# A change to a kernel

A Trainium2 kernel in raw Bass. Each change is traced through the code before it is run; then its result is given, and at the end why.

## The inputs

From the reference program:

~~~python
D_MODEL = 1024
BATCH = 1
SEQ = 256
DEPTH = 2
EPS = 1e-6
ROPE_THETA = 10000.0
D_FF = 2816
CONV_K = 4
BLOCK = 128
D_MIX = 2 * D_MODEL
SSD_WIDTH = D_MIX // 2
SSD_HEAD_DIM = 64
SSD_HEADS = SSD_WIDTH // SSD_HEAD_DIM
SSD_GROUPS = 2
SSD_STATE = 128
SSD_CONV_DIM = SSD_WIDTH + 2 * SSD_GROUPS * SSD_STATE
SSD_CHUNK = 128
ML_WIDTH = D_MIX - SSD_WIDTH
ML_HEADS = 4
ML_V_DIM = ML_WIDTH // ML_HEADS
ML_QK_DIM = ML_V_DIM // 2
ML_CHUNK = 128
HY_SPLITS = (SSD_WIDTH, SSD_CONV_DIM, SSD_HEADS, ML_HEADS * ML_QK_DIM, ML_HEADS * ML_QK_DIM,
             ML_WIDTH, ML_WIDTH, ML_HEADS, ML_HEADS)
HY_IN = sum(HY_SPLITS)
ATT_HEAD_DIM = 64
ATT_HEADS = D_MODEL // ATT_HEAD_DIM
IDX_HEADS = ATT_HEADS // 2
IDX_DIM = ATT_HEAD_DIM
TOPK_MAX = 256
SA_SPLITS = (ATT_HEADS * ATT_HEAD_DIM, ATT_HEAD_DIM, ATT_HEAD_DIM, IDX_HEADS * IDX_DIM, IDX_DIM, IDX_HEADS)
SA_IN = sum(SA_SPLITS)
N_EVEN = (DEPTH + 1) // 2
N_ODD = DEPTH // 2
GRID_W = 64
NA_HEADS = 8
NA_HEAD_DIM = 64
def setup_inputs(seed=0):
    out = dict(first_inputs(seed))
    for name, value in second_inputs(seed + 1).items():
        if name != "x":
            out[name + "_2"] = value
    return out
def setup_inputs(seed=0):
    import zlib
    import numpy as np
    out = dict(_drawn_inputs(seed))
    spreads = {}
    factors = {'hy_conv_b': 2.89,
     'hy_d_skip': 3.611,
     'hy_igate_bias': 64.0,
     'hy_mlstm_norm': 3.438,
     'sa_q_norm': 8.0,
     'sa_k_norm': 8.0,
     'na_q_norm_2': 8.0,
     'na_k_norm_2': 8.0,
     'na_rpb_2': 5.971,
     'gla_gf_up_2': 2.669,
     'gla_gf_bias_2': 22.546,
     'gla_gb_bias_2': 43.04,
     'gla_out_norm_2': 3.886,
     'mla_cq_norm_2': 8.0,
     'mla_ckv_norm_2': 8.0,
     'mla_q_norm_2': 8.0,
     'mla_k_norm_2': 8.0,
     'ffn2_norm_2': 2.696,
     'gla_gb_up_2': 8.0}
    for name, (base, spread) in spreads.items():
        noise = np.random.default_rng([zlib.crc32(name.encode()), seed]).standard_normal(out[name].shape)
        drawn = base * np.exp(spread * noise) if base else spread * noise
        out[name] = __import__('jax').numpy.asarray(drawn.astype(out[name].dtype))
    for name, factor in factors.items():
        out[name] = (out[name] * factor).astype(out[name].dtype)
    return out
~~~

## The kernel

This version passes the check below. Parts that the changes do not touch are left out, as marked.

~~~python
from contextlib import ExitStack
import concourse.bass as bass
import numpy as np
from concourse import mybir
F32 = mybir.dt.float32
F32R = mybir.dt.float32r
BF16 = mybir.dt.bfloat16
I32 = mybir.dt.int32
ALU = mybir.AluOpType
ACT = mybir.ActivationFunctionType
AX = mybir.AxisListType
P = 128
S = 256
TT = S // P
D = 1024
KD = D // P
FF = 2816
DEPTH = 2
EPS = 1e-6
# ... lines 20 to 24 left out
COLS = 256
CHUNKS = FF // COLS
# ... lines 27 to 47 left out
SA_H, SA_IH, SA_D = 16, 8, 64
# ... lines 49 to 51 left out
SA_TILES = (4, 5, 6, 0, 1, 2, 3)
SA_W = [min(COLS, SA_IN - i * COLS) for i in SA_TILES]
# ... lines 54 to 117 left out
    def __call__(self, sem, n=1):
# ... lines 119 to 131 left out
class Thread:
    def __init__(self, e, step):
        self.e, self.step = e, step
        self.see, self.banks, self.piece = Tally(), Banks(), 0
    def link(self, ins):
        ins.then_inc(self.step, 1)
        self.e.wait_ge(self.step, self.see(self.step))
    def done(self, ins, sem):
        ins.then_inc(sem, 1)
        self.e.wait_ge(sem, self.see(sem))
def two_blocks(nc, A, out):
    with ExitStack() as ctx:
        def sb(name, shape, dt=F32, where=ctx):
            return where.enter_context(nc.sbuf_tensor(name, shape, dt))
        def sem(name):
            return ctx.enter_context(nc.semaphore(name))
        xT = sb("xT", [P, KD, S])
# ... lines 149 to 169 left out
        pos_i = sb("pos_i", [P, TT], I32)
# ... lines 171 to 180 left out
        down_rows = silu_gate[:, 1, :].rearrange("p (f s) -> p f s", f=2)
        square_rows = squares[:, :].rearrange("p (b f s) -> p b f s", b=4, f=2)
        stat = sb("stat", [P, 4, 32])
# ... lines 184 to 187 left out
        bank = ctx.enter_context(nc.psum_tensor("bank", [P, 4, 512], F32))
# ... lines 189 to 297 left out
        piece_done = sem("piece_done")
# ... lines 299 to 303 left out
        sa_flip, sa_flipped, sa_value = sem("sa_flip_full"), sem("sa_flipped"), sem("sa_value_full")
        sa_out_hi, sa_out_lo = sem("sa_out_hi"), sem("sa_out_lo")
        sa_mask, sa_diag_made, sa_summed = sem("sa_mask_ready"), sem("sa_diag_made"), sem("sa_index_summed")
# ... lines 307 to 312 stand in the diff
        na_flip, na_flipped, na_value, na_hi, na_lo = (
            sem("na_flip_full"), sem("na_flipped"), sem("na_value_full"), sem("na_out_hi"), sem("na_out_lo"))
        gl_flip, gl_flipped = sem("gl_flip_full"), sem("gl_flip_taken")
# ... lines 316 to 327 left out
        down_low, down_added, first_full, first_ready = (
            sem("down_low_rows"), sem("down_added"), sem("last_pair_first_full"), sem("last_pair_first_ready"))
        x_flipped, last_full, out_ready = sem("x_flipped"), sem("last_rows_full"), sem("out_rows_ready")
        acc_full, acc_taken = sem("acc_full"), sem("acc_taken")
        x_ready, hT_hi, hT_ready = sem("x_ready"), sem("hT_hi"), sem("hT_ready")
        x_squares, sums_ready, sums_full = sem("x_squares"), sem("sums_ready"), sem("sums_full")
# ... lines 334 to 337 left out
        mix_pair_full = sem("mix_out_second_pair_full")
# ... lines 339 to 410 left out
        def next_hi(t):
            t.piece += 1
            split_hi(t, t.piece - 1 + LEAD)
        def next_lo(t):
            t.piece += 1
            split_lo(t, t.piece - 1 + LEAD)
        def through(t):
            return SLOTS + t.piece
# ... lines 419 to 449 left out
        def ffn_sync(t, wg, wu, wd, last=False):
# ... lines 451 to 461 left out
            if last:
# ... lines 463 to 471 left out
        def high_of(banks):
            return banks[:, :, 0:S]
        def low_of(banks):
            return banks[:, :, S:2 * S]
        def down_banks(b):
            return (acc, bank, bank, acc)[b][:, (0, 0, 2, 2)[b]:(2, 2, 4, 4)[b], :]
        def ffn_up(t, c, s, which, between=None, narrow_first=None):
            pe = t.e
            tiles = up_banks(c, which)
# ... lines 481 to 551 left out
        def down_tile(pe, rows_hl, moving, d, first, last, passes=PASSES):
# ... lines 553 to 557 left out
        def ffn_down(t, b, s, k0, k1, split_end):
            pe = t.e
            tiles = down_banks(b)
# ... lines 561 to 572 left out
            if split_end:
                wide(0, True)
                narrow(0, False).then_inc(first_full, 1)
# ... lines 576 to 588 left out
        def ffn_tensor(t, k):
# ... lines 590 to 600 left out
            done = CHUNKS * k
            for c in range(1, CHUNKS):
                for which in range(2):
                    if k == 0 and c == 1 and which == 0:
                        pe.wait_ge(acc_taken, 4 * t.acc_uses)
# ... lines 606 to 608 left out
                    if c == 1 and which == 0:
                        pe.wait_ge(acc_taken, 4 * t.acc_uses)
                    if c == 1 and which == 1:
                        pe.wait_ge(totals_taken, k + 1)
                        if k == 0:
                            pe.wait_ge(up_out, done + 1)
                            flip_gains_tensor(t)
                    if c > 1:
                        pe.wait_ge(up_out if which else gate_out, done + c - 1)
# ... lines 618 to 625 left out
            for b in range(4):
                for j, (k0, k1) in enumerate(DOWN_KS):
# ... lines 628 to 630 left out
                    if b == 0:
                        pe.wait_ge(gated_ready, done + (k1 + 1) // 2)
                    split_end = b == 3 and j == len(DOWN_KS) - 1
                    ffn_down(t, b, s, k0, k1, split_end)
        def last_down_tensor(t, done):
# ... lines 636 to 645 left out
            for h in range(2):
                pe.wait_ge(up_out if h else gate_out, done + CHUNKS - 1)
                for j, (k0, k1) in enumerate(LAST_KS):
                    s = arrived(t)
                    if h == 0:
                        pe.wait_ge(gated_ready, done + (k1 + 1) // 2)
# ... lines 652 to 662 left out
        def x_flip_tensor(t, done):
            pe = t.e
            pe.wait_ge(up_out, done + CHUNKS)
# ... lines 666 to 671 left out
        def ffn_scalar(t, k):
            act = t.e
            p = t.piece
            for c in range(CHUNKS):
# ... lines 676 to 682 left out
                act.activation(low_rows[:, 0, :, :], low_of(up_banks(c, 0)), ACT.Copy).then_inc(gate_low, 1)
# ... lines 684 to 691 left out
                act.activation(low_rows[:, 1, :, :], low_of(up_banks(c, 1)), ACT.Copy).then_inc(up_low, 1)
# ... lines 693 to 707 left out
        def ffn_down_scalar(t, at):
            act = t.e
            def high(k):
                act.activation(hT[:, 0, k, :], xT[:, k, :], ACT.Copy, scale=gain[:, at + k:at + k + 1]).then_inc(hT_hi, 1)
            def low_out(f0, f1):
                act.activation(down_rows[:, f0:f1, :], low_of(down_banks(b))[:, f0:f1, :], ACT.Copy).then_inc(down_low, 1)
            for b in range(4):
                next_hi(t)
                next_hi(t)
                if b < 3:
# ... lines 718 to 720 left out
                    act.wait_ge(x_ready, t.see(x_ready))
                    high(2 * b)
                    high(2 * b + 1)
                else:
                    act.wait_ge(first_ready, t.see(first_ready))
                    high(2 * b)
                    act.wait_ge(x_ready, t.see(x_ready))
                    high(2 * b + 1)
                act.activation(square_rows[:, b, :, :], xT[:, 2 * b:2 * b + 2, :], ACT.Square).then_inc(x_squares, 1)
# ... lines 730 to 764 left out
        def ffn_vector(t, k):
            dve = t.e
            p = t.piece
            for c in range(CHUNKS):
# ... lines 769 to 772 left out
                dve.tensor_tensor(v, high_of(up_banks(c, 0)), low_rows[:, 0, :, :], ALU.add).then_inc(gate_out, 1)
# ... lines 774 to 786 left out
                dve.tensor_tensor(up_rows, high_of(up_banks(c, 1)), low_rows[:, 1, :, :], ALU.add).then_inc(up_out, 1)
# ... lines 788 to 810 left out
        def ffn_down_vector(t, at):
            dve = t.e
            def added(k0, k1, sig):
                v, f0, f1 = xT[:, k0:k1, :], k0 % 2, k0 % 2 + k1 - k0
                dve.wait_ge(down_low, t.see(down_low))
                dve.scalar_tensor_tensor(v, high_of(down_banks(b))[:, f0:f1, :], 0.5, v, ALU.mult, ALU.add)\
                    .then_inc(down_added, 1)
                dve.wait_ge(down_added, t.see(down_added))
                dve.scalar_tensor_tensor(v, down_rows[:, f0:f1, :], 0.5, v, ALU.mult, ALU.add).then_inc(sig, 1)
                dve.wait_ge(sig, t.see(sig))
            def both_added(f, sig):
                v = xT[:, 2 * b + f, :]
                dve.scalar_tensor_tensor(v, low_of(down_banks(b))[:, f, :], 0.5, v, ALU.mult, ALU.add).then_inc(down_added, 1)
                dve.wait_ge(down_added, t.see(down_added))
                dve.scalar_tensor_tensor(v, high_of(down_banks(b))[:, f, :], 0.5, v, ALU.mult, ALU.add).then_inc(sig, 1)
                dve.wait_ge(sig, t.see(sig))
            def low(k):
                dve.wait_ge(hT_hi, t.see(hT_hi))
                dve.scalar_tensor_tensor(hT[:, 1, k, :], xT[:, k, :], gain[:, at + k:at + k + 1],
                                         hT[:, 0, k, :].bitcast(F32), ALU.mult, ALU.subtract).then_inc(hT_ready, 1)
            for b in range(4):
# ... lines 832 to 839 left out
                else:
                    dve.wait_ge(first_full, t.see(first_full))
# ... lines 842 to 846 left out
                dve.wait_ge(x_squares, t.see(x_squares))
# ... lines 848 to 852 left out
        def acc_is_free(t):
            t.e.wait_ge(acc_taken, 4 * t.acc_uses)
# ... lines 855 to 896 left out
        def pre_scalar(t, at):
            act = t.e
            for b in range(4):
                act.wait_ge(x_ready, t.see(x_ready))
# ... lines 901 to 903 left out
            act.activation(squares[:, :], xT[:, :, :].rearrange("p k s -> p (k s)"), ACT.Square).then_inc(x_squares, 1)
# ... lines 905 to 916 left out
        def add_vector(t, b, scale):
# ... lines 918 to 924 left out
            ins.then_inc(x_ready, 1)
            dve.wait_ge(x_ready, t.see(x_ready))
            dve.sem_inc(acc_taken, 1)
            t.see(acc_taken)
        def pre_vector(t, at, scale):
# ... lines 930 to 932 left out
            def low(b):
                dve.wait_ge(hT_hi, t.see(hT_hi, 2))
                for k in (2 * b, 2 * b + 1):
                    dve.scalar_tensor_tensor(hT[:, 1, k, :], xT[:, k, :], gain[:, at + k:at + k + 1],
                                             hT[:, 0, k, :].bitcast(F32), ALU.mult, ALU.subtract).then_inc(hT_ready, 1)
# ... lines 938 to 945 left out
        def sums_vector(t):
            dve = t.e
            dve.wait_ge(x_squares, t.see(x_squares))
# ... lines 949 to 967 left out
        def root_vector(t, total, d, last_factor=False):
            dve = t.e
            o, n = total.offset % 32, total.shape[-1]
            v, y, w = (stat[:, j, o:o + n] for j in (1, 2, 3))
            t.link(dve.tensor_scalar(v, total, 1.0 / d, EPS, ALU.mult, ALU.add))
            t.link(dve.tensor_scalar(y.bitcast(I32), v.bitcast(I32), -0.5, float(0x5f3759df), ALU.mult, ALU.add))
            def weight():
                if n == 1:
                    t.link(dve.scalar_tensor_tensor(w, y, y, v, ALU.mult, ALU.mult))
                else:
                    t.link(dve.tensor_tensor(w, y, y, ALU.mult))
                    t.link(dve.tensor_tensor(w, w, v, ALU.mult))
            weight()
            t.link(dve.scalar_tensor_tensor(total, w, 0.375, w, ALU.mult, ALU.mult))
            t.link(dve.scalar_tensor_tensor(total, w, -1.25, total, ALU.mult, ALU.add))
            t.link(dve.scalar_tensor_tensor(y, total, 1.875, y, ALU.add, ALU.mult))
            weight()
            t.link(dve.tensor_scalar(w, w, -0.5, 1.5, ALU.mult, ALU.add))
            if last_factor:
                return y, w
            t.link(dve.tensor_tensor(y, y, w, ALU.mult))
            return y
        def squares_wanted(t):
            t.e.sem_inc(norm_src, 1)
# ... lines 992 to 1050 left out
        def flip_alone_vector(t, n):
            t.e.sem_inc(flip_src, 1)
            for k0 in range(0, n, 2):
                t.banks.take()
        def flip_vector(t, dst, n, scale=None, rows_out=P):
            t.e.sem_inc(flip_src, 1)
# ... lines 1057 to 1068 left out
        def split_flip_vector(t, dst, n, scale=None, signal=True):
            if signal:
                t.e.sem_inc(flip_src, 1)
# ... lines 1072 to 1139 left out
        def pair_scalar(t, pair, dst, done, func=ACT.Copy, scale=root_col):
            for a in range(TT):
                if a == 0:
                    t.e.wait_ge(full[pair[0]], t.banks.filled[pair[0]])
                else:
                    t.e.wait_ge(piece_done, SLOTS + done)
                t.e.activation(dst[:, a, :], bank_of(pair[a]), func, scale=scale[:, a:a + 1]).then_inc(taken[pair[a]], 1)
        def project_scalar(t, dsts, func=ACT.Copy):
            for dst in dsts:
                b = t.banks.take(by_piece=True)
                next_hi(t)
                t.e.wait_ge(piece_done, through(t))
# ... lines 1152 to 1163 left out
        def project_rows_vector(t, dsts, scale=1.0):
            dve = t.e
            for dst in dsts:
                b = t.banks.take(by_piece=True)
                next_lo(t)
                dve.wait_ge(piece_done, through(t))
# ... lines 1170 to 1228 left out
        def hybrid_tensor(t):
# ... lines 1230 to 1385 left out
            pe.wait_ge(acc_taken, 4 * t.acc_uses)
# ... lines 1387 to 1445 left out
        def hybrid_scalar(t):
# ... lines 1447 to 1471 left out
            def wide_out(at, done, dst, func=ACT.Copy):
                for a in range(TT):
                    if a == 0:
                        act.wait_ge(hy_wide_full, t.see(hy_wide_full))
                    else:
                        act.wait_ge(piece_done, SLOTS + done)
# ... lines 1478 to 1551 left out
            squared = []
            def values(c, heads):
                for h in heads:
                    b = filled(t)
                    act.activation(hm[:, c, h, :], bank[:, b, 0:ML_VA], ACT.Copy)
                    if c:
                        act.wait_ge(*squared[h])
                    squared.append((taken[b], t.banks.uses[b]))
                    act.activation(junk[:, h, :], bank[:, b, 0:ML_V], ACT.Square,
                                   accum_out=stat[:, 0, 8 + c * ML_H + h:9 + c * ML_H + h]).then_inc(taken[b], 1)
            def squares_of(g):
                act.wait_ge(hy_gated, g + 1)
                for a in range(TT):
                    ins = act.activation(zg[:, a, g * 512:(g + 1) * 512], xs[:, a, g * 512:(g + 1) * 512], ACT.Square,
                                         accum_out=stat[:, 0, 2 * a + g:2 * a + g + 1])
                ins.then_inc(hy_squares, 1)
# ... lines 1568 to 1594 left out
        def hybrid_vector(t):
# ... lines 1596 to 1610 left out
            def xbc_out(i, b, piece):
# ... lines 1612 to 1615 left out
                dve.sem_inc(hy_rows_in, 1)
# ... lines 1617 to 1657 left out
            for c in range(TT):
                cc = slice(c * P, (c + 1) * P)
                last = c * P + P - 1
# ... lines 1661 to 1678 left out
            dve.sem_inc(hy_decay_in, 1)
# ... lines 1680 to 1702 left out
            def query_out(n, b):
                dve.scalar_tensor_tensor(qk[n], halves(b), float(P) ** -0.5 if n < 2 else 1.0, root_rows(2), ALU.mult,
                                         ALU.mult).then_inc(taken[b], 1)
            def qk_out(n, b):
                dve.wait_ge(piece_done, through(t))
# ... lines 1708 to 1718 left out
            dve.wait_ge(piece_done, through(t) + 2)
# ... lines 1720 to 1756 left out
            def add_diag(g):
                dve.wait_ge(hy_diag, 4 * g + 4)
                for c in range(TT):
                    v = xs[:, c, g * 512:(g + 1) * 512]
                    t.done(dve.tensor_tensor(v, v, acc[:, 2 * c + g, :], ALU.add), acc_taken)
# ... lines 1762 to 1791 left out
            root_vector(t, stat[:, 0, 0:4], 512)
            dve.sem_inc(hy_roots, 1)
# ... lines 1794 to 1805 left out
            total = stat[:, 0, 8:16]
            t.link(dve.tensor_tensor(total, total, hden[:, 1, :], ALU.mult))
            t.link(dve.tensor_tensor(total, total, hden[:, 1, :], ALU.mult))
            y = root_vector(t, total, ML_V)
# ... lines 1810 to 1830 left out
        def index_tensor(t, heads):
# ... lines 1832 to 1837 left out
                                   sa_kiT[r:r + 64, 0, 0:n], start=True, stop=True)
                mm.then_inc(full[b], 1)
                made.append((taken[b], t.banks.uses[b]))
# ... lines 1841 to 1848 stand in the diff
            for d in range(KD):
                if d == 0:
                    pe.wait_ge(sa_out_lo, k + 1)
# ... lines 1852 to 1873 left out
        def out_rows_tail(t):
# ... lines 1875 to 1877 left out
            for d, k in order:
                if k == 7 and d == 0:
                    pe.wait_ge(sa_out_lo, SA_H // 2)
# ... lines 1881 to 1884 left out
        def sparse_tensor(t):
# ... lines 1886 to 1905 left out
            pe.wait_ge(acc_taken, 4 * t.acc_uses)
# ... lines 1907 to 1939 left out
            def values(n):
                if n:
                    pe.wait_ge(sa_out_lo, n)
                for st, o, m in ((0, 0, S), (1, S, P)):
                    for h in (2 * n, 2 * n + 1):
                        r = lo(h)
                        mm = pe.matmul(bank[r:r + 64, value_bank, st * P:S], sa[:, st, SA_V:SA_V + SA_D],
# ... lines 1947 to 1955 left out
            for j in range(1, SA_H // 2 + 2):
                if j < SA_H // 2:
# ... lines 1958 to 1961 left out
                    if j == SA_H // 4:
# ... lines 1963 to 1966 left out
                if j == SA_H // 4 - 1:
# ... lines 1968 to 1976 left out
                if j <= SA_H // 2:
# ... lines 1978 to 1981 left out
                if j <= SA_H // 2:
# ... lines 1983 to 1992 left out
            pe.wait_ge(sa_out_lo, SA_H // 2 - 1)
# ... lines 1994 to 2002 left out
        def index_scalar(t, heads):
            for h in heads:
                b = filled(t)
                t.e.activation(sa_index[:, h, :], bank[:, b, 0:SA_ROW], ACT.Relu,
                               scale=float(SA_IH) ** -0.5 * float(SA_D) ** -0.5).then_inc(taken[b], 1)
# ... lines 2008 to 2013 left out
        def head_root(h):
            return stat[:, 2, 16 * (h // 8):16 * (h // 8) + 16].rearrange("p (a n) -> p n a", a=TT)[:, h % 8, :]
        def sparse_scalar(t):
            act = t.e
            tiles = [sa[:, :, i * COLS:i * COLS + w] for i, w in zip(SA_TILES, SA_W)]
# ... lines 2019 to 2021 left out
            def out_of(j, b=None):
# ... lines 2023 to 2026 left out
                for a in range(TT):
                    ins = act.activation(tiles[j][:, a, :], halves(b, SA_W[j])[:, a, :], ACT.Copy, scale=root_col[:, a:a + 1])
                ins.then_inc(taken[b], 1)
                return out_at
            def squares_of(tile, at):
                return act.activation(squares[:, 0:1024].rearrange("p (a n d) -> p a n d", a=TT, d=64)[:, :, at:at + 4, :],
                                      tile.rearrange("p a (n d) -> p a n d", d=64), ACT.Square)
# ... lines 2034 to 2052 left out
            squares_of(tiles[3], 0)
# ... lines 2054 to 2061 left out
            squares_of(tiles[4], 4).then_inc(squares_ready, 1)
# ... lines 2063 to 2065 left out
            def root_of(half):
                v, w = stat[:, 1, 16 * half:16 * half + 16], stat[:, 3, 16 * half:16 * half + 16]
# ... lines 2068 to 2070 left out
                act.activation(stat[:, 2, 16 * half:16 * half + 16], v, ACT.Copy, scale=-1.0).then_inc(sa_root, 1)
            flip_scaled_scalar(t, sa_kT, 1)
            flip_scaled_scalar(t, sa_qT[:, 0:2, :], 2, float(SA_D) ** -0.5)
# ... lines 2074 to 2077 left out
            squares_of(tiles[5], 0).then_inc(sa_late_squares, 1)
# ... lines 2079 to 2090 left out
            last = out_of(6)
            exp_of(1)
            def normed(h):
                act.wait_ge(sa_inverse, h - NORM_ON_SCALAR[0] + 1)
                for a, o, n in SA_PARTS:
                    ins = act.activation(sa_prob[:, h % 3, o:o + n], sa_prob[:, h % 3, o:o + n], ACT.Copy,
                                         scale=sa_r[:, h % 2, a:a + 1])
                ins.then_inc(sa_norm, 1)
            for j in range(1, SA_H // 2 + 2):
                if j == 2:
# ... lines 2101 to 2113 stand in the diff
                if j > 1:
                    act.wait_ge(sa_value, j - 1)
                    act.activation(hT[:, 0, j - 2, :], bank[:, value_bank, 0:S], ACT.Copy).then_inc(sa_out_hi, 1)
# ... lines 2117 to 2123 stand in the diff
                    next_hi(t)
        def sparse_vector(t):
            dve = t.e
            cos, sin = rope1[:, 0, :, :], rope1[:, 1, :, :]
# ... lines 2128 to 2163 left out
            dve.sem_inc(flip_src, 2)
            dve.wait_ge(squares_ready, t.see(squares_ready))
            t.link(dve.tensor_reduce(stat[:, 0, 16:18], squares[:, 1024:1024 + TT * 64].rearrange("p (a d) -> p a d", a=TT),
                                     AX.X, ALU.add))
            y = root_vector(t, stat[:, 0, 16:18], 64)
# ... lines 2169 to 2178 left out
            dve.sem_inc(flip_src, 1)
# ... lines 2180 to 2192 left out
            dve.sem_inc(flip_src, 2)
            def mean_of(half):
                dve.tensor_scalar(stat[:, 1, 16 * half:16 * half + 16], stat[:, 0, 16 * half:16 * half + 16], 1.0 / SA_D, EPS,
                                  ALU.mult, ALU.add).then_inc(sa_mean, 1)
            t.link(dve.tensor_reduce(stat[:, 0, 0:16], squares[:, 0:1024].rearrange("p (n d) -> p n d", n=16), AX.X, ALU.add))
            dve.sem_inc(norm_src, 1)
# ... lines 2199 to 2209 left out
            for turn_n in range(TOPK // 8):
# ... lines 2211 to 2218 left out
                else:
                    t.done(ins, sa_max)
# ... lines 2221 to 2232 left out
            def normed(h):
                dve.wait_ge(sa_exp, h + 1)
                ins = dve.reciprocal(sa_r[:, h % 2, :], sa_m[:, h % 4, 1, :])
                if h in NORM_ON_SCALAR:
                    ins.then_inc(sa_inverse, 1)
                    return
                t.link(ins)
                for a, o, n in SA_PARTS:
                    ins = dve.tensor_tensor(sa_prob[:, h % 3, o:o + n], sa_prob[:, h % 3, o:o + n],
                                            sa_r[:, h % 2, a:a + 1].to_broadcast([P, n]), ALU.mult)
                ins.then_inc(sa_norm, 1)
            def late_sums(at):
                dve.wait_ge(sa_late_squares, at // 4 + 1)
                ins = dve.tensor_reduce(stat[:, 0, 16:32].rearrange("p (a n) -> p a n", a=TT)[:, :, at:at + 4],
                                        squares[:, 0:1024].rearrange("p (a n d) -> p a n d", a=TT, d=64)[:, :, at:at + 4, :],
# ... lines 2248 to 2259 stand in the diff
                    dve.wait_ge(sa_out_hi, j - 1)
                    dve.tensor_tensor(hT[:, 1, j - 2, :], bank[:, value_bank, 0:S], hT[:, 0, j - 2, :].bitcast(F32),
                                      ALU.subtract).then_inc(sa_out_lo, 1)
                if j < SA_H // 2:
# ... lines 2264 to 2274 stand in the diff
            t.piece = n0 + 9
        def triple_sync(t, l):
            w = A["w_in_2"][l]
# ... lines 2278 to 2353 left out
        def combine(t, n, parts=(0, 1)):
            dve = t.e
            for a in parts:
                if a == 0:
                    dve.wait_ge(acc_full, t.see(acc_full))
                else:
                    dve.wait_ge(piece_done, through(t))
# ... lines 2361 to 2366 left out
            dve.sem_inc(acc_taken, 4)
            t.see(acc_taken, 4)
            dve.sem_inc(gt_free, 1)
        def combine_half(t, n):
# ... lines 2371 to 2373 left out
            else:
                dve.wait_ge(piece_done, through(t))
# ... lines 2376 to 2379 left out
            dve.sem_inc(acc_taken, 2)
            t.see(acc_taken, 2)
# ... lines 2382 to 2387 left out
        def na_tensor(t, l, pair):
            pe = t.e
            base, pairs = NA_H * l, NA_H // 2 * l
            last = None
            lo = lambda h: 64 * (h % 2)
            def fill(i):
                nonlocal pair, last
# ... lines 2395 to 2416 left out
                if i == 9:
                    last = arrived(t)
                if i >= 9:
                    pair_tensor(t, pair, 1, last, (i - 9,))
# ... lines 2421 to 2460 left out
        def na_scalar(t, l, pair):
# ... lines 2462 to 2464 left out
            def fill(i):
                nonlocal pair
                if i == 4:
                    b = filled(t)
                    act.activation(gqT[:, :, :], bank_of(b).rearrange("p (j s) -> p j s", j=2), ACT.Copy,
                                   scale=float(GLA_DK) ** -0.5).then_inc(taken[b], 1)
# ... lines 2471 to 2518 left out
        def na_vector(t, l):
# ... lines 2520 to 2534 left out
            def normed(h):
                dve.wait_ge(na_exp, base + h + 1)
                t.link(dve.reciprocal(soft_r[:, h % 2, :], soft_m[:, h % 2, 1, :]))
                for a in range(TT):
                    ins = dve.tensor_scalar(soft[:, h % 3, a, :], soft[:, h % 3, a, :],
                                            soft_r[:, h % 2, a:a + 1], None, ALU.mult)
                ins.then_inc(na_norm, 1)
# ... lines 2542 to 2564 left out
        def grow(t):
# ... lines 2566 to 2577 left out
            dve.sem_inc(gla_qk, 1)
# ... lines 2579 to 2655 left out
        def gla_vector(t, l):
# ... lines 2657 to 2659 left out
            for d in range(2):
# ... lines 2661 to 2677 left out
                dve.sem_inc(taken[of_half[1 - c % 2]], 1)
# ... lines 2679 to 2685 left out
            dve.sem_inc(gla_state, 1)
# ... lines 2687 to 2851 left out
        def triple_tensor(t, l):
# ... lines 2853 to 2879 left out
            pe.wait_ge(acc_taken, 4 * t.acc_uses)
# ... lines 2881 to 2944 left out
            def wide(d, weights, ks, first=False, last=False):
                for k in ks:
                    mm = pe.matmul(out_bank(d).rearrange("p (h s) -> p h s", h=2), weights(0, d, k), mixT[:, :, k, :],
                                   start=(first and k == ks[0]), stop=(last and k == ks[-1]), skip_group_check=True)
                return mm
            def narrow(d, weights, ks, first=False, last=False):
                for k in ks:
                    mm = pe.matmul(out_bank(d)[:, 0:S], weights(1, d, k), mixT[:, 0, k, :],
                                   start=(first and k == ks[0]), stop=(last and k == ks[-1]), skip_group_check=True)
# ... lines 2954 to 2962 left out
            pe.wait_ge(acc_taken, 4 * t.acc_uses - 2)
# ... lines 2964 to 2971 left out
            pe.wait_ge(acc_taken, 4 * t.acc_uses)
# ... lines 2973 to 2988 left out
            for d in (0, 1):
                mm = narrow(d, w, range(4, 8), last=True)
# ... lines 2991 to 2994 left out
            for d in (2, 3):
                mm = wide(d, w, range(4, 8), last=True)
            mm.then_inc(mix_pair_full, 1)
            for d in (4, 5):
                wide(d, w, range(4, 8))
            for d in (4, 5):
                mm = narrow(d, w, range(4, 8), last=True)
# ... lines 3002 to 3004 left out
            wide(6, w, range(KD), last=True).then_inc(first_full, 1)
            wide(7, w, range(KD), first=True)
            narrow(7, w, range(KD), last=True).then_inc(piece_done, 1)
            t.banks.skip(turned)
        def triple_scalar(t, l):
# ... lines 3010 to 3024 left out
            for i in range(2):
                for a in range(TT):
                    o = 2 * i + a
                    ins = act.activation(squares[:, o * 256:(o + 1) * 256], z[:, a, Z_CQ + i * 256:Z_CQ + (i + 1) * 256],
                                         ACT.Square, accum_out=stat[:, 0, 24 + o:25 + o])
# ... lines 3030 to 3042 left out
            for i, n in enumerate((3, 4)):
                for c in range(n):
                    if c == n - 1:
                        b = t.banks.take(by_piece=True)
                        next_hi(t)
                        act.wait_ge(piece_done, through(t))
                    else:
                        b = filled(t)
                    for a, o, x, w in latent_parts(i, c):
                        src, root = bank[:, b, o:o + w], stat[:, 2, 24 + 2 * i + a:25 + 2 * i + a]
# ... lines 3053 to 3064 left out
            for a in range(TT):
                ins = act.activation(kr[:, a, 0:64], z[:, a, Z_KR:Z_KR + 64], ACT.Square,
                                     accum_out=stat[:, 0, 28 + a:29 + a])
# ... lines 3068 to 3108 left out
                    next_hi(t)
                b = filled(t)
                act.activation(mixT[:, 0, k0:k0 + 2, :], halves(b), ACT.Copy, scale=0.5).then_inc(mix_hi, 1)
            t.banks.skip(turned)
            mix_out_scalar(t, l)
        def mix_out_banks(b):
            return (bank, acc, acc, bank)[b][:, (0, 0, 2, 2)[b]:(2, 2, 4, 4)[b], :]
        def mix_out_scalar(t, l):
            act = t.e
# ... lines 3118 to 3144 stand in the diff
            def both_added(f, sig):
                v = xT[:, 6 + f, :]
                dve.tensor_tensor(v, low_of(mix_out_banks(3))[:, f, :], v, ALU.add).then_inc(down_added, 1)
                dve.wait_ge(down_added, t.see(down_added))
                dve.tensor_tensor(v, high_of(mix_out_banks(3))[:, f, :], v, ALU.add).then_inc(sig, 1)
                dve.wait_ge(sig, t.see(sig))
            def low(k):
# ... lines 3152 to 3191 stand in the diff
            return gain[:, at:at + 1]
        def triple_vector(t, l):
            dve = t.e
# ... lines 3195 to 3204 left out
            root_vector(t, stat[:, 0, 24:28], 256)
            dve.sem_inc(c_roots, 1)
# ... lines 3207 to 3233 left out
            dve.sem_inc(norm_src, 1)
            t.see(norm_src)
            dve.wait_ge(squares_ready, t.see(squares_ready))
            dve.tensor_reduce(stat[:, 0, 0:8], squares[:, 0:1536].rearrange("p (n d) -> p n d", n=8), AX.X, ALU.add)
            t.link(dve.tensor_reduce(stat[:, 0, 8:16], k_squares.rearrange("p (n d) -> p n d", n=8), AX.X, ALU.add))
            of_heads = lambda ap: ap.rearrange("p (a h) -> p a h", a=TT)
            t.link(dve.tensor_tensor(of_heads(stat[:, 0, 8:16]), of_heads(stat[:, 0, 8:16]),
                                     stat[:, 0, 28:30].unsqueeze(2).to_broadcast([P, TT, MLA_H]), ALU.add))
            y = root_vector(t, stat[:, 0, 0:16], MLA_QK)
            dve.tensor_scalar(mla_scale[:, :], y[:, 0:8], float(MLA_QK) ** -0.5, None, ALU.mult)
# ... lines 3244 to 3277 left out
            dve.sem_inc(na_src, 1)
# ... lines 3279 to 3333 left out
        def setup_vector(t):
# ... lines 3335 to 3350 left out
            c2 = float(np.float32(np.floor((two_pi - c1) * 2 ** 24) / 2 ** 24))
# ... lines 3352 to 3358 left out
            dve.sem_inc(to_act, 1)
        block = ctx.enter_context(nc.Block())
        @block.sync
        def _(sp):
            t = Thread(sp, steps["sp"])
            for n in range(4):
                ffn_sync(t, *FFNS[2 * n][:3])
                MIXERS[n][1](t, *MIXERS[n][5])
                ffn_sync(t, *FFNS[2 * n + 1][:3], last=(n == 3))
# ... lines 3368 to 3412 left out
        def _(act):
# ... lines 3414 to 3430 left out
            act.activation(squares[:, 1024:2048], acc[:, 2:4, :].rearrange("p b n -> p (b n)"), ACT.Square).then_inc(x_squares, 1)
            act.activation(xT[:, 4:8, :].rearrange("p k s -> p (k s)"), acc[:, 2:4, :].rearrange("p b n -> p (b n)"), ACT.Copy)\
                .then_inc(x_late, 1)
            t.see(x_ready, 4)
# ... lines 3435 to 3446 left out
        def _(pool):
# ... lines 3448 to 3473 left out
            for at in (0, 4):
                half = slice(at, at + 4)
                pool.wait_ge(sa_late_squares, at // 4 + 1)
                for n in range(4):
                    ins = pool.tensor_tensor(turned[n][:, :, half, :], halves_of[n % 2][:, :, half, :],
                                             sa_rope[:, n, :, :].unsqueeze(2).to_broadcast([P, TT, 4, 32]), ALU.mult)
                t.link(ins)
                pool.tensor_tensor(halves_of[0][:, :, half, :], turned[0][:, :, half, :], turned[1][:, :, half, :],
# ... lines 3482 to 3487 stand in the diff
                if l:
                    layer_rows(l)
                rpb = A["na_rpb_2"]
# ... lines 3491 to 3505 left out
                pool.sem_inc(bias_ready, 1)
        @block.vector
        def _(dve):
# ... lines 3509 to 3513 left out
            t.done(dve.memset(ones[:, :], 1.0), setup_v)
# ... lines 3515 to 3532 left out
            dve.sem_inc(x_ready, 2)
            dve.sem_inc(acc_taken, 2)
            for counted in (acc_full, acc_taken, x_ready):
# ... lines 3536 to 3538 left out
            for n in range(4):
# ... lines 3540 to 3544 left out
                if n in (1, 2):
                    dve.sem_inc(bias_room, 1)
# ... lines 3547 to 3553 left out
        def _(pe):
            t = Thread(pe, steps["pe"])
            t.acc_uses = t.roots = 0
            pe.sem_inc(piece_done, SLOTS)
# ... lines 3558 to 3606 left out
~~~

## The check

Each version is built for the chip and then run in the instruction-level simulator with its race detector on. The run must end, and the outputs must be finite and agree with the reference within bounds. A version can fail by a data race, a semaphore race, a deadlock, NaN or inf, wrong values, a read of memory that it has not written, or a refusal by the build. The simulator fills memory that was never written with NaN and refuses most reads of bytes that still belong to an earlier tile.

## Change 1, to the kernel above

~~~diff
--- before.py
+++ after.py
@@ -307,6 +307,7 @@
         sa_late_full, sa_late_taken = sem("sa_late_query_full"), sem("sa_late_query_taken")
         sa_late_squares, sa_late_turned = sem("sa_late_squares"), sem("sa_late_query_turned")
         sa_inverse = sem("sa_inverse_ready")
+        sa_late_summed, sa_late_root = sem("sa_late_squares_summed"), sem("sa_late_root_ready")
         sa_mean, sa_root = sem("sa_mean_square_ready"), sem("sa_root_ready")
         na_score, na_biased, na_max, na_exp, na_norm = (
             sem("na_score_full"), sem("na_biased"), sem("na_max_ready"), sem("na_exp_ready"), sem("na_norm_ready"))
@@ -1841,8 +1842,9 @@
             return made
         OUT_STEPS = (3, 4, 5, 6, 7, 8)
         BOTH_NORMED = (2, 3, 4, 5, 6, 7)
-        HI_STEPS = (4, 6, 8, 9)
-        NORM_ON_SCALAR = (2, 3)
+        HI_STEPS = (8, 9)
+        HI_BEHIND_FLIP = (5, 7)
+        NORM_ON_SCALAR = (3,)
         LOW_STEPS = (3, 4, 6, 7, 9)
         def out_row(t, s, k):
             pe = t.e
@@ -2101,13 +2103,13 @@
                     normed(2 * j - 1)
                 if j <= SA_H // 2:
                     flipped(2 * j - 2)
+                if j in HI_BEHIND_FLIP:
+                    next_hi(t)
                 if j == SA_H // 4 - 1:
                     act.wait_ge(sa_late_full, 1)
                     act.activation(sa_qT[:, 4:8, :].rearrange("p (b k) s -> p b (k s)", b=2), acc[:, 0:2, :], ACT.Copy,
                                    scale=float(SA_D) ** -0.5).then_inc(sa_late_taken, 1)
                 if j == 1:
-                    act.wait_ge(*last)
-                    squares_of(tiles[6], 4).then_inc(sa_late_squares, 1)
                     flip_scaled_scalar(t, sa_qT[:, 2:4, :], 2, float(SA_D) ** -0.5)
                 if j < SA_H // 2:
                     exp_of(2 * j)
@@ -2117,7 +2119,8 @@
                 if j <= SA_H // 2:
                     flipped(2 * j - 1)
                 if j == 1:
-                    normed(2 * j)
+                    act.wait_ge(*last)
+                    squares_of(tiles[6], 4).then_inc(sa_late_squares, 1)
                 if j < SA_H // 2:
                     exp_of(2 * j + 1)
                 for _ in range(HI_STEPS.count(j)):
@@ -2248,12 +2251,20 @@
                                         AX.X, ALU.add)
                 t.link(ins)
             for j in range(SA_H // 2 + 2):
+                if j == SA_H // 4:
+                    dve.wait_ge(sa_late_root, 1)
                 if j < SA_H // 2:
                     masked(2 * j)
                 if 1 <= j <= SA_H // 2 and j - 1 not in BOTH_NORMED:
                     normed(2 * j - 1)
                 if j < SA_H // 2:
                     masked(2 * j + 1)
+                if j == 2:
+                    late_sums(4)
+                    v, y = stat[:, 1, 16:32], stat[:, 2, 16:32]
+                    t.link(dve.tensor_scalar(v, stat[:, 0, 16:32], 1.0 / SA_D, EPS, ALU.mult, ALU.add))
+                    dve.tensor_scalar(y.bitcast(I32), v.bitcast(I32), -0.5, float(0x5f3759df), ALU.mult, ALU.add)\
+                        .then_inc(sa_late_summed, 1)
                 if j == LOW_STEPS[0]:
                     split_lo(t, n0 + 7)
                 if j > 1:
@@ -2264,11 +2275,8 @@
                     normed(2 * j)
                     if j in BOTH_NORMED:
                         normed(2 * j + 1)
-                if j in (1, 2):
-                    late_sums(4 * j - 4)
-                if j == 3:
-                    y, w = root_vector(t, stat[:, 0, 16:32], SA_D, last_factor=True)
-                    t.link(dve.scalar_tensor_tensor(y, y, -1.0, w, ALU.mult, ALU.mult))
+                if j == 1:
+                    late_sums(0)
                 for n, step in enumerate(LOW_STEPS):
                     if n and step == j:
                         split_lo(t, n0 + 7 + n)
@@ -3118,27 +3126,36 @@
             at = G_FFN2 + 8 * l
             def high(k):
                 act.activation(hT[:, 0, k, :], xT[:, k, :], ACT.Copy, scale=gain[:, at + k:at + k + 1]).then_inc(hT_hi, 1)
-            next_hi(t)
-            next_hi(t)
-            for b in range(4):
-                if b < 3:
-                    if b == 0:
-                        act.wait_ge(piece_done, through(t))
-                    elif b == 1:
-                        act.wait_ge(mix_pair_full, l + 1)
-                    else:
-                        act.wait_ge(piece_done, through(t))
-                    act.activation(down_rows[:, :, :], low_of(mix_out_banks(b)), ACT.Copy).then_inc(down_low, 1)
-                    if b != 1:
-                        next_hi(t)
-                else:
-                    act.wait_ge(first_ready, t.see(first_ready))
-                    high(2 * b)
-                act.wait_ge(x_ready, t.see(x_ready))
-                if b < 3:
-                    high(2 * b)
-                high(2 * b + 1)
+            def low_copied(b):
+                act.activation(down_rows[:, :, :], low_of(mix_out_banks(b)), ACT.Copy).then_inc(down_low, 1)
+            def squared(b):
                 act.activation(square_rows[:, b, :, :], xT[:, 2 * b:2 * b + 2, :], ACT.Square).then_inc(x_squares, 1)
+            next_hi(t)
+            next_hi(t)
+            act.wait_ge(piece_done, through(t))
+            low_copied(0)
+            act.wait_ge(mix_pair_full, l + 1)
+            act.wait_ge(x_ready, t.see(x_ready))
+            low_copied(1)
+            high(0)
+            high(1)
+            act.wait_ge(x_ready, t.see(x_ready))
+            act.wait_ge(piece_done, through(t) + 1)
+            low_copied(2)
+            next_hi(t)
+            high(2)
+            high(3)
+            act.wait_ge(x_ready, t.see(x_ready))
+            high(4)
+            high(5)
+            for b in range(3):
+                squared(b)
+            act.wait_ge(first_ready, t.see(first_ready))
+            high(6)
+            act.wait_ge(x_ready, t.see(x_ready))
+            high(7)
+            next_hi(t)
+            squared(3)
         def mix_out_vector(t, l):
             dve = t.e
             at = G_FFN2 + 8 * l
@@ -3152,40 +3169,42 @@
                 dve.wait_ge(hT_hi, t.see(hT_hi))
                 dve.scalar_tensor_tensor(hT[:, 1, k, :], xT[:, k, :], gain[:, at + k:at + k + 1],
                                          hT[:, 0, k, :].bitcast(F32), ALU.mult, ALU.subtract).then_inc(hT_ready, 1)
-            next_lo(t)
-            next_lo(t)
-            for b in range(4):
-                if b < 3:
-                    if b == 0:
-                        dve.wait_ge(piece_done, through(t))
-                    elif b == 1:
-                        dve.wait_ge(mix_pair_full, l + 1)
-                    else:
-                        dve.wait_ge(piece_done, through(t))
-                    v = xT[:, 2 * b:2 * b + 2, :]
-                    dve.wait_ge(down_low, t.see(down_low))
-                    dve.tensor_tensor(v, high_of(mix_out_banks(b)), v, ALU.add).then_inc(down_added, 1)
-                    dve.wait_ge(down_added, t.see(down_added))
-                    dve.tensor_tensor(v, down_rows[:, :, :], v, ALU.add).then_inc(x_ready, 1)
-                    dve.wait_ge(x_ready, t.see(x_ready))
-                    if b:
-                        dve.sem_inc(acc_taken, 2)
-                        t.see(acc_taken, 2)
-                    if b != 1:
-                        next_lo(t)
-                    low(2 * b)
-                    low(2 * b + 1)
+            def pair_added(b):
+                v = xT[:, 2 * b:2 * b + 2, :]
+                dve.tensor_tensor(v, high_of(mix_out_banks(b)), v, ALU.add).then_inc(down_added, 1)
+                dve.wait_ge(down_low, t.see(down_low))
+                dve.wait_ge(down_added, t.see(down_added))
+                dve.tensor_tensor(v, down_rows[:, :, :], v, ALU.add).then_inc(x_ready, 1)
+                dve.wait_ge(x_ready, t.see(x_ready))
+            next_lo(t)
+            next_lo(t)
+            dve.wait_ge(piece_done, through(t))
+            pair_added(0)
+            dve.wait_ge(mix_pair_full, l + 1)
+            pair_added(1)
+            dve.wait_ge(piece_done, through(t) + 1)
+            pair_added(2)
+            dve.sem_inc(acc_taken, 4)
+            t.see(acc_taken, 4)
+            low(0)
+            low(1)
+            next_lo(t)
+            for k in range(2, 6):
+                low(k)
+            dve.wait_ge(first_full, t.see(first_full))
+            both_added(0, first_ready)
+            dve.wait_ge(piece_done, through(t) + 1)
+            both_added(1, x_ready)
+            low(6)
+            low(7)
+            next_lo(t)
+            for b in range(1, 4):
+                if b == 1:
+                    dve.wait_ge(x_squares, t.see(x_squares, 2))
                 else:
-                    dve.wait_ge(first_full, t.see(first_full))
-                    both_added(0, first_ready)
-                    low(2 * b)
-                    dve.wait_ge(piece_done, through(t))
-                    both_added(1, x_ready)
-                    low(2 * b + 1)
-                dve.wait_ge(x_squares, t.see(x_squares))
-                if b:
-                    t.link(dve.tensor_tensor(square_rows[:, 0, :, :], square_rows[:, 0, :, :], square_rows[:, b, :, :],
-                                             ALU.add))
+                    dve.wait_ge(x_squares, t.see(x_squares))
+                t.link(dve.tensor_tensor(square_rows[:, 0, :, :], square_rows[:, 0, :, :], square_rows[:, b, :, :],
+                                         ALU.add))
             dve.tensor_tensor(sums[:, :], squares[:, 0:S], squares[:, S:2 * S], ALU.add).then_inc(sums_ready, 1)
         def c_gain(l, k):
             at = (G_CQ if k < 2 else G_CKV) + 2 * l + k % 2
@@ -3482,6 +3501,18 @@
                                    ALU.subtract)
                 t.done(pool.tensor_tensor(halves_of[1][:, :, half, :], turned[2][:, :, half, :], turned[3][:, :, half, :],
                                           ALU.add), sa_late_turned)
+            total, v, y, w = (stat[:, j, 16:32] for j in range(4))
+            pool.wait_ge(sa_late_summed, 1)
+            t.link(pool.tensor_tensor(w, y, y, ALU.mult))
+            t.link(pool.tensor_tensor(w, w, v, ALU.mult))
+            t.link(pool.tensor_scalar(total, w, 0.375, -1.25, ALU.mult, ALU.add))
+            t.link(pool.tensor_tensor(total, total, w, ALU.mult))
+            t.link(pool.tensor_scalar(total, total, 1.875, None, ALU.add))
+            t.link(pool.tensor_tensor(y, total, y, ALU.mult))
+            t.link(pool.tensor_tensor(w, y, y, ALU.mult))
+            t.link(pool.tensor_tensor(w, w, v, ALU.mult))
+            t.link(pool.tensor_scalar(w, w, 0.5, -1.5, ALU.mult, ALU.add))
+            t.done(pool.tensor_tensor(y, y, w, ALU.mult), sa_late_root)
             win = late(C_WIN, GRID_W)
             for l in range(DEPTH):
                 pool.wait_ge(bias_room, l + 1)
~~~

### Trace

1. Hunks in order.
- H1: new semaphores `sa_late_summed`, `sa_late_root`.
- H2: `HI_STEPS` (4,6,8,9) becomes (8,9) plus `HI_BEHIND_FLIP` (5,7); `NORM_ON_SCALAR` becomes (3,).
- H3, H4 (ScalarE): `next_hi` at j = 5, 7; `squares_of(tiles[6], 4)` moves to the end of j = 1; `normed(2)` leaves ScalarE.
- H5, H6 (VectorE): `late_sums(4)` and the root seed move into j = 2, on `stat[:, 0..2, 16:32]`; wait on `sa_late_root` at j = 4; `root_vector` at j = 3 goes.
- H7, H8: `mix_out_scalar` and `mix_out_vector` unrolled and reordered; touch `down_rows`, `xT`, `hT`, `square_rows`, `acc`, `bank`, `piece_done`, `down_low`, `down_added`, `x_ready`, `acc_taken`, `x_squares`.
- H9: GpSimd finishes the root in `stat[:, 0..3, 16:32]`.

2. `sa_inverse` count. ScalarE keeps `normed(2 * j - 1)` at j = 2, so h = 3, and waits for `h - NORM_ON_SCALAR[0] + 1` = 1. VectorE increments it once, at h = 3. Head 2 is now normed on VectorE at j = 2 and increments `sa_norm` there. Are `sa_norm` increments ordered? VectorE gives heads 0, 1, 2; ScalarE's head 3 follows `sa_inverse`, attached to the reciprocal that VectorE issues after head 2's multiply; the Trainium skill, "PSUM — Partial Sum Buffer", states VectorE's queue is strict FIFO. Head 4 on VectorE waits for `sa_exp` ≥ 5, and `exp_of(4)` follows `normed(3)` on ScalarE. The chain holds as far as printed. `sa_r[:, 1]`, read by ScalarE at h = 3, is rewritten at h = 5 behind `sa_exp` ≥ 6.

3. `next_hi` count in the sparse block's loop over j: four before, four now (5, 7, 8, 9). The first two come later than before (end of 4 becomes start of 5, end of 6 becomes start of 7). VectorE's `split_lo` steps are 3, 4, 6, 7, 9. `split_hi`, `split_lo`, `flipped` and the tensor loop are left out, so a cycle cannot be traced fully. At j = 7 ScalarE's `next_hi` stands behind `flipped(12)`, which needs head 12 normed at VectorE's j = 6, ahead of that step's `split_lo`; no printed cycle.

4. Late squares. `sa_late_squares` reaches 1 before the loop and 2 at the end of ScalarE's j = 1. `late_sums(0)` at j = 1 waits for 1. `late_sums(4)` at j = 2 waits for 2 after `masked(5)`. ScalarE reaches the square after `flipped(1)`, which needs head 1 normed at VectorE's j = 1, earlier. Does `masked(4)` or `masked(5)` need `exp_of(3)`? That only follows the square on ScalarE, so no cycle forms. GpSimd's second half waits for 2 as well; its `sa_late_turned` feeds TensorE at `j == SA_H // 4 - 1` = 3, not before.

5. Root on GpSimd. `late_sums` ends in `t.link`, v is linked, the seed increments `sa_late_summed`, GpSimd waits for 1, and every GpSimd step is linked. All operands are SBUF fp32. Arithmetic: total = (0.375w − 1.25)w + 1.875, as in `root_vector`. The last factor 0.5w − 1.5 is the negative of −0.5w + 1.5, so y·w equals the old `y * -1.0 * w`. Sign and value agree. `tensor_scalar(total, total, 1.875, None, ALU.add)` has the one-scalar form already in `na_vector`; GpSimd lists elementwise work as slow, not illegal.

6. Reader of the root. `head_root(h)` reads `stat[:, 2, 16:32]` for h ≥ 8. VectorE waits on `sa_late_root` at j = 4 before `masked(8)`. A ScalarE use in `exp_of(8)` would follow `masked(8)` through the max semaphore; those lines are left out. Earlier users of columns 16:32 (`root_vector(t, stat[:, 0, 16:18], 64)`) precede the seed on VectorE. Later VectorE users follow the j = 4 wait. No open access found.

7. `mix_out` piece counts. Let P be `through(t)` after the two first `next_hi`. Old waits: b = 0 at P, b = 2 at P+1, b = 3 at P+2. New ScalarE: P, then `through(t) + 1` = P+1. New VectorE: P, P+1, then after one `next_lo`, `through(t) + 1` = P+2. Four splits each, unchanged. Does P+1 need the delayed third split? That split prepares piece index + `LEAD`; with `LEAD` ≥ 1 the split serves a later phase. The value of `LEAD` is left out.

8. `down_rows` reuse. `low_copied(1)` follows `x_ready` #1, attached to the add that reads `down_rows` for b = 0. `low_copied(2)` follows `x_ready` #2. VectorE's read waits on `down_low`. Closed both ways.

9. PSUM banks in `pair_added`. Old order: `dve.wait_ge(down_low, ...)` then `dve.tensor_tensor(v, high_of(mix_out_banks(b)), v, ALU.add)`. New order: the read of `high_of` comes first, and the `down_low` wait after it. For b = 0, `mix_out_banks(0)` is `bank[:, 0:2, :]`. `high_of` is columns 0:256 and `low_of` columns 256:512 of each 512-float row, one 2 KiB bank per row. ScalarE: `act.wait_ge(piece_done, P)`, then `low_copied(0)` reads columns 256:512 of banks 0 and 1, all 128 partitions. VectorE: `dve.wait_ge(piece_done, P)`, then reads columns 0:256 of the same banks. Is either ordered after the other? ScalarE does not wait on `down_added`; VectorE waits on `down_low` only after its read. Both are released by the same increment. The Trainium skill, "PSUM — Partial Sum Buffer", states that two engines on one bank and quadrant collide, ScalarE read with VectorE read included, even on disjoint columns, and that guarding must be by bank, not address. The removed wait was that guard: an unordered PSUM bank conflict.

10. The other pairs. b = 1 (`acc[:, 0:2]`): VectorE starts its high read right after `x_ready` #1 and `mix_pair_full`; ScalarE starts `low_copied(1)` on the same two conditions. Unordered again. b = 2 (`acc[:, 2:4]`): both follow `x_ready` #2 and P+1, the same conflict. Three per layer, on every schedule.

11. Remaining counts. `acc_taken`: 2+2 became 4, after `pair_added(2)`, whose `down_low` wait covers ScalarE's reads. `hT_hi`: eight increments, eight waits in order 0..7. `x_ready`: four increments, four waits. `x_squares`: the first wait is for 2, covering rows 0 and 1, then 3 and 4. `squared(0..2)` follow `x_ready` #3 and read `xT[:, 0:6]`, while `both_added` writes `xT[:, 6:8]`. Cycle test: `low(0)` needs `high(0)`, issued after `x_ready` #1; `high(6)` needs `first_ready`, given after `low(5)`, which needs only `high(5)`. No deadlock.

12. Weighing. The sparse-block changes run earlier but show no fault on the printed lines; steps 3 and 6 leave some doubt in left-out code. The bank conflict of steps 9 and 10 is present on every schedule, first at b = 0 of the first `mix_out`. The doubt is whether the detector flags two reads in one bank; the Trainium skill does not say. The forecast is a data race by PSUM bank conflict between `low_copied(0)` and the high add of `pair_added(0)`.

Verdict before the run: it fails with a data race (chance of passing: 30 in 100).

### Result

The version failed with a data race.

~~~text
PsumBankConflict: PSUM bank conflict (core 0): DVE READ(bank) and the earlier Activation READ(bank) both use PSUM bank 4, partitions 0-31, and nothing orders them: the earlier instruction is Activation instruction #950 and engine DVE is only synchronized with Activation instructions through #949.
Prior Instruction I-2693 : ACT Activation wait:S[piece_done]>=252 out=[dt.float32@silu_gate_set+512:[[1024, 128], [1, 512]]] in=[dt.float32@bank_set+256:[[2048, 128], [512, 2], [1, 256]], 0, 1, 0] func=ActivationFunctionType.Copy  update:S[down_low_rows]++1
Current Instruction I-6824 : DVE TensorTensor wait:S[piece_done]>=252 out=[dt.float32@xT_set:[[2048, 128], [1, 512]]] in=[dt.float32@bank_set:[[2048, 128], [512, 2], [1, 256]], dt.float32@xT_set:[[2048, 128], [1, 512]]] op=AluOpType.add  update:S[down_added]++1
~~~

## Trying a fix

Step 9 found it: I-2693 is `low_copied(0)`, I-6824 the high add of `pair_added(0)`. Both wait for `piece_done` 252 and read PSUM bank 4. The `down_low` wait must precede that add; inside `pair_added`, this also mends both pairs of step 10.

~~~diff
--- before.py
+++ after.py
@@ -3172,6 +3172,6 @@
             def pair_added(b):
                 v = xT[:, 2 * b:2 * b + 2, :]
+                dve.wait_ge(down_low, t.see(down_low))
                 dve.tensor_tensor(v, high_of(mix_out_banks(b)), v, ALU.add).then_inc(down_added, 1)
-                dve.wait_ge(down_low, t.see(down_low))
                 dve.wait_ge(down_added, t.see(down_added))
                 dve.tensor_tensor(v, down_rows[:, :, :], v, ALU.add).then_inc(x_ready, 1)
~~~

Each high add now starts only after ScalarE's copy of the same banks has completed. Counts stay the same. No cycle forms: `low_copied(1)` and `low_copied(2)` need only the `x_ready` of the pair before. The remaining risk is a fault hidden behind this one, in the delayed splits, the later squares or the single `acc_taken` increment of 4; the printed waits appear to cover them. Chance of passing: 87 in 100.

The patched version passed the check.

The pass confirms that the bank conflict is gone and that no other fault shows in the simulator; the patched version was not run on a chip. The patch cures the fault and gives up the overlap of the high add with the low copy. The forecast's "need only the `x_ready` of the pair before" is false: `low_copied(1)` also waits for `mix_pair_full`, and `low_copied(2)` for `piece_done`.

## Why change 1 failed

The deciding rule comes from the Trainium skill, "PSUM — Partial Sum Buffer": two engines must be kept apart by bank and 32-partition quadrant, reads included. Before the change, the `down_low` wait ahead of the high read did this.

On a chip, overlapping reads raise `PSUM_COLLISION` (status 1004) and mostly return wrong data, so a run in which the two reads overlap would be harmed.

The trace in hindsight. Step 9 decided it, and it holds. Step 2 is false in one place: VectorE calls `normed(2 * j)`, so it norms head 2 at j = 1, not at j = 2; the order that the step concludes still holds, since head 3's reciprocal comes at j = 2. Step 1 is loose: `late_sums(4)` already stood at the end of j = 2, and only the root seed came from j = 3. Steps 1 and 4 place `squares_of(tiles[6], 4)` at the end of ScalarE's j = 1; it stands after `flipped(1)` and before `exp_of(3)`, and step 4's conclusion does not depend on this.

The result settles step 12's doubt: the detector does flag two reads of one bank. The conflicts of step 10, at b = 1 and b = 2, were not run to; in the patched version the restored wait covers b = 0, 1 and 2. Steps 2, 3, 4, 6 and 7 rested in part on left-out lines (`masked`, `flipped`, `split_hi`, `split_lo`, `exp_of`, `LEAD`). The patched version keeps the sparse-block and GpSimd changes, so the simulator finds no fault there; that settles nothing about the chip.

To carry over. When a wait is moved below a PSUM read because the data it guards is needed only later, check whether it also kept two engines off the same bank and quadrant. Reads by two engines of disjoint columns in one bank and quadrant still need an order.
